# A change to a kernel

A Trainium2 kernel in Tile. Each change is traced through the code before it is run; then its result is given, and at the end why.

## The inputs

From the reference program:

~~~python
D_MODEL = 1024
BATCH = 1
SEQ = 2048
DEPTH = 1
D_MIX = D_MODEL
HEAD_DIM = 64
A_WIDTH = D_MIX // 4
A_BLOCKS = A_WIDTH // HEAD_DIM
A_BLOCK = HEAD_DIM
CONV_W = 4
LRU_C = 8.0
B_WIDTH = 3 * D_MIX // 8
B_HEADS = B_WIDTH // HEAD_DIM
B_DK = HEAD_DIM
B_DV = HEAD_DIM
B_FDIM = B_HEADS * B_DK
CHUNK = 64
C_WIDTH = D_MIX - A_WIDTH - B_WIDTH
C_HEADS = C_WIDTH // HEAD_DIM
C_HEAD = HEAD_DIM
C_LORA_W = 64
C_LORA_A = 64
C_LORA_G = 128
C_COLS = 3 * C_WIDTH + C_LORA_W + C_LORA_A + C_LORA_G
P_SIZES = (A_WIDTH, A_WIDTH, B_FDIM, B_FDIM, B_WIDTH, B_WIDTH, C_COLS)
P_WIDTH = 2 * A_WIDTH + 2 * B_FDIM + 2 * B_WIDTH + C_COLS
D_FF = -(-8 * D_MODEL // (3 * 256)) * 256
NORM_EPS = 1e-6
GN_EPS = 64e-5
kernel_name = 'hybrid_rglru_hgrn2_rwkv7_block'
_first_inputs = setup_inputs
_narrow_inputs = setup_inputs
~~~

The reference program's inputs, by name, type and shape:

~~~text
x: float32 [1, 2048, 1024]
c: float32 [1, 1024]
norm1_g: float32 [1, 1024]
norm2_g: float32 [1, 1024]
ada_w: float32 [1, 1024, 6144]
ada_b: float32 [1, 6144]
w_in: float32 [1, 1024, 3456]
conv_w: float32 [1, 4, 256]
conv_b: float32 [1, 256]
rg_w: float32 [1, 4, 64, 64]
rg_b: float32 [1, 256]
ig_w: float32 [1, 4, 64, 64]
ig_b: float32 [1, 256]
lru_lam: float32 [1, 256]
hgrn_lb: float32 [1, 384]
rwkv_mu: float32 [1, 1408]
rwkv_w0: float32 [1, 384]
rwkv_w_up: float32 [1, 64, 384]
rwkv_a0: float32 [1, 384]
rwkv_a_up: float32 [1, 64, 384]
rwkv_g_up: float32 [1, 128, 384]
rwkv_k_k: float32 [1, 384]
rwkv_k_a: float32 [1, 384]
rwkv_r_k: float32 [1, 6, 64]
rwkv_lnx_w: float32 [1, 384]
rwkv_lnx_b: float32 [1, 384]
mix_beta: float32 [1, 1024]
w_out: float32 [1, 1024, 1024]
ffn_w_gate: float32 [1, 1024, 2816]
ffn_w_up: float32 [1, 1024, 2816]
ffn_w_down: float32 [1, 2816, 1024]
final_g: float32 [1024]
~~~

## The kernel

This version passes the check below.

~~~python
from contextlib import contextmanager
from itertools import chain, islice, zip_longest
import numpy as np
import concourse.bass as bass
import concourse.tile as tile
from concourse import mybir
from concourse._compat import with_exitstack
F = mybir.dt.float32
R = mybir.dt.float32r
I8 = mybir.dt.int8
AF = mybir.ActivationFunctionType
OP = mybir.AluOpType
PSUM = bass.MemoryType.PSUM
T = 2048
D = 1024
FF = 2816
TB = 512
KC = D // 128
NB = T // TB
NF = FF // 128
NIN = 27
NCH = TB // 64
NG = TB // 128
EPS = 1e-6
GN_EPS = 64e-5
DEC = 0.6065306597126334
PCOLS = {}
IN_ORDER = (25, 26, 19, 16, 22, 7, 4, 10, 13, 0, 2, 20, 17, 23, 8, 5, 11, 14, 1, 3, 21, 18, 24, 9, 6, 12, 15)
def _param_cols():
    n = 0
    for name, k in (("c", 8), ("n1", 8), ("n2", 8), ("ada_b", 48), ("conv_w", 8), ("conv_b", 2), ("rg_b", 2),
                    ("ig_b", 2), ("lam", 2), ("lb", 3), ("mu", 11), ("w0", 3), ("a0", 3), ("k_k", 3), ("k_a", 3),
                    ("r_k", 3), ("lnx_w", 3), ("lnx_b", 3), ("beta", 8), ("final_g", 8)):
        PCOLS[name] = (n, n + k)
        n += k
    return n
NPAR = _param_cols()
@with_exitstack
def hybrid_kernel(ctx, tc, x, par, ada_w, w_in, rgw, igw, w_up, a_up, g_up, w_out,
                  w_gate, w_upf, w_down, cst, msk, out):
    nc = tc.nc
    V, A, G, PE, SP = nc.vector, nc.scalar, nc.gpsimd, nc.tensor, nc.sync
    cp = ctx.enter_context(tc.tile_pool(name="cp", bufs=1))
    dp = ctx.enter_context(tc.tile_pool(name="dp", bufs=1))
    mp = ctx.enter_context(tc.tile_pool(name="mp", bufs=1))
    pp = ctx.enter_context(tc.tile_pool(name="pp", bufs=1, space=PSUM))
    clock = {"feed": 0, "mix": 1000000, "dense": 2000000}
    @contextmanager
    def level(name):
        outer = tc.cur_priority
        tc.cur_priority = clock[name]
        yield
        clock[name] = tc.cur_priority
        tc.cur_priority = outer
    def act(o, i, f=AF.Copy, **k):
        return A.activation(o, i, f, **k)
    def stt(o, a, s, b, op0, op1):
        return V.scalar_tensor_tensor(o, a, s, b, op0=op0, op1=op1)
    def ts(o, a, s1, s2, op0, op1):
        return V.tensor_scalar(o, a, s1, s2, op0=op0, op1=op1)
    NBUF = {"tr": 10, "th": 8}
    def tile_of(tag, dt=F):
        return mp.tile([128, 520], dt, name=tag, bufs=NBUF[tag])
    def tr_():
        return tile_of("tr")[:, 0:TB]
    def tr65_():
        return tile_of("tr").rearrange("p (c t) -> p c t", t=65)
    def th_():
        return tile_of("th")[:, 0:TB]
    def bank(tag, bufs):
        return pp.tile([128, 512], F, name=tag, bufs=bufs)
    def pm_():
        return bank("pm", 2)
    def ph_():
        return bank("ph", 2)
    def xs_():
        return dp.tile([128, TB], F, name="xs", bufs=11)
    def parts_():
        return dp.tile([128, TB], R, name="hh", bufs=16), dp.tile([128, TB], R, name="hl", bufs=16)
    P = cp.tile([128, NPAR], F, name="P")
    SP.dma_start(P, par)
    def pc(name, i=0):
        a, b = PCOLS[name]
        assert a + i < b
        return P[:, a + i:a + i + 1]
    def pcs(name):
        a, b = PCOLS[name]
        return P[:, a:b]
    C = mp.tile([128, 384 + 520], F, name="C")
    SP.dma_start(C, cst[:, 128:])
    ident = C[:, 0:128]
    cen = C[:, 128:256]
    gmask = C[:, 256:384]
    d0 = C[:, 384:904]
    M = mp.tile([128, 6, TB // 2], I8, name="M")
    def raw_w(src):
        w = dp.tile([128, TB], F, name="wr", bufs=3)
        SP.dma_start(w[:, :src.shape[1]], src)
        return w
    for l in range(0, 6, 2):
        V.tensor_copy(M[:, l:l + 2, :].rearrange("p l t -> p (l t)"), raw_w(msk[:, l * TB // 2:l * TB // 2 + TB]))
    cs = cp.tile([128, 8], F, name="cs")
    act(cs, pcs("c"), AF.Sigmoid)
    V.tensor_mul(cs, cs, pcs("c"))
    ab = PCOLS["ada_b"][0]
    Q = cp.tile([128, 80], F, name="Q")
    A1, B1 = Q[:, 64:72], Q[:, 72:80]
    aones = cp.tile([128, 128], R, name="aones")
    V.memset(aones.bitcast(F), 1.0)
    bones = cp.tile([128, 128], R, name="bones")
    V.tensor_copy(bones, raw_w(cst[:, 0:128])[:, 0:128])
    ones = cp.tile([128, 128], F, name="ones")
    V.memset(ones, 1.0)
    epsc = cp.tile([128, 3], F, name="epsc")
    V.memset(epsc[:, 0:1], EPS)
    V.memset(epsc[:, 1:2], GN_EPS)
    V.memset(epsc[:, 2:3], 1e-12)
    eps_n, eps_g, eps_k = epsc[:, 0:1], epsc[:, 1:2], epsc[:, 2:3]
    Q2 = cp.tile([128, 32], F, name="Q2")
    omu, nkk, oka, lb, olb = Q[:, 0:11], Q[:, 11:14], Q[:, 14:17], Q[:, 17:20], Q[:, 20:23]
    sp, nsp8, sp8 = Q[:, 24:26], Q[:, 26:28], Q[:, 28:30]
    s1, s2, s3 = Q[:, 32:35], Q[:, 35:38], Q[:, 38:41]
    A2, B2, G1, G2 = Q2[:, 0:8], Q2[:, 8:16], Q2[:, 16:24], Q2[:, 24:32]
    ts(omu, pcs("mu"), -1.0, 1.0, OP.mult, OP.add)
    ts(nkk, pcs("k_k"), -1.0, None, OP.mult, OP.bypass)
    ts(oka, pcs("k_a"), -1.0, 1.0, OP.mult, OP.add)
    V.tensor_sub(s1, pcs("lb"), pcs("lb"))
    act(s1, s1, AF.Exp)
    V.reciprocal(s2, s1)
    V.tensor_mul(s1, s1, s2)
    V.tensor_sub(lb, s1, s1)
    ts(olb, lb, -1.0, 1.0, OP.mult, OP.add)
    act(s1[:, 0:2], pcs("lam"), AF.Abs)
    act(s1[:, 0:2], s1[:, 0:2], AF.Exp, scale=-1.0)
    ts(s2[:, 0:2], s1[:, 0:2], 1.0, None, OP.add, OP.bypass)
    act(s3[:, 0:2], s2[:, 0:2], AF.Ln)
    ts(s2[:, 0:2], s2[:, 0:2], -1.0, None, OP.add, OP.bypass)
    ts(sp, s2[:, 0:2], 0.0, None, OP.is_equal, OP.bypass)
    V.tensor_add(s2[:, 0:2], s2[:, 0:2], sp)
    V.tensor_add(s3[:, 0:2], s3[:, 0:2], sp)
    V.reciprocal(s2[:, 0:2], s2[:, 0:2])
    V.tensor_mul(s3[:, 0:2], s3[:, 0:2], s2[:, 0:2])
    V.tensor_mul(s3[:, 0:2], s3[:, 0:2], s1[:, 0:2])
    ts(s2[:, 0:2], pcs("lam"), -1.0, 0.0, OP.mult, OP.max)
    V.tensor_add(sp, s2[:, 0:2], s3[:, 0:2])
    ts(nsp8, sp, -8.0, None, OP.mult, OP.bypass)
    ts(sp8, sp, 8.0, None, OP.mult, OP.bypass)
    wau = mp.tile([128, 384], F, name="wau")
    SP.dma_start(wau[0:64], w_up)
    SP.dma_start(wau[64:128], a_up)
    gup = mp.tile([128, 384], F, name="gup")
    SP.dma_start(gup, g_up)
    rgt = mp.tile([128, 2, 128], F, name="rgt")
    igt = mp.tile([128, 2, 128], F, name="igt")
    for j in range(2):
        SP.dma_start(rgt[:, j, :], rgw[j])
        SP.dma_start(igt[:, j, :], igw[j])
    ADA = {0: B1, 1: A1, 2: G1, 3: B2, 4: A2, 5: G2}
    def ada_tile(w, part, half, k):
        c = part * D + half * 512
        SP.dma_start(w, ada_w[k * 128:(k + 1) * 128, c:c + 512])
    def ada_scale(part):
        if part in (1, 4):
            dst = ADA[part]
            stt(dst, dst, 1.0, pcs("n1" if part == 1 else "n2"), OP.add, OP.mult)
    def ada_pe(part, half, tile):
        h = slice(half * 4, half * 4 + 4)
        dst, o = ADA[part], ab + part * 8
        p = ph_()
        for k in range(KC):
            w = tile()
            ada_tile(w, part, half, k)
            for j in range(4):
                PE.matmul(p[:, j:j + 1], w[:, j * 128:(j + 1) * 128], cs[:, k:k + 1], start=(k == 0 and j == 0),
                          stop=False, skip_group_check=True)
            yield
        V.tensor_add(dst[:, h], p[:, 0:4], P[:, o:o + 8][:, h])
    def ada_dve(part, half, tile):
        h = slice(half * 4, half * 4 + 4)
        dst, o = ADA[part], ab + part * 8
        with level("feed"):
            acc = xs_()
        for k in range(KC):
            with level("feed"):
                w = tile()
                ada_tile(w, part, half, k)
                if k:
                    stt(acc, w, cs[:, k:k + 1], acc, OP.mult, OP.add)
                else:
                    ts(acc, w, cs[:, k:k + 1], None, OP.mult, OP.bypass)
            yield
        with level("feed"):
            p = bank("pd", 2)
            for j in range(4):
                PE.matmul(p[:, j:j + 1], acc[:, j * 128:(j + 1) * 128], ones[:, 0:1], start=(j == 0), stop=False,
                          skip_group_check=True)
            V.tensor_add(dst[:, h], p[:, 0:4], P[:, o:o + 8][:, h])
    def ada_rest():
        for part in range(2, 6):
            for half in range(2):
                yield from ada_dve(part, half, lambda: dp.tile([128, TB], F, name="wr", bufs=3))
            with level("feed"):
                ada_scale(part)
    def split(src, hi, lo):
        act(hi, src)
        G.tensor_sub(lo, src, hi.bitcast(F))
    def split_v(src, hi, lo):
        act(hi, src)
        V.tensor_sub(lo, src, hi.bitcast(F))
    def w_parts():
        return dp.tile([128, TB], R, name="wh", bufs=4), dp.tile([128, TB], R, name="wl", bufs=4)
    def load_w(src, fn):
        ws = []
        with level("feed"):
            for c in range(0, src.shape[1], TB):
                n = min(TB, src.shape[1] - c)
                w = raw_w(src[:, c:c + n])
                hi, lo = w_parts()
                fn(w[:, :n], hi[:, :n], lo[:, :n])
                ws.append((hi, lo))
        return ws
    def project(h, ws):
        p = bank("pd", 2)
        n, tot = 0, 3 * len(h)
        with level("dense"):
            for k, (hh, hl) in enumerate(h):
                wh, wl = ws[k // 4]
                c = slice((k % 4) * 128, (k % 4 + 1) * 128)
                for a, b in ((wh, hh), (wh, hl), (wl, hh)):
                    PE.matmul(p, a[:, c], b, start=(n == 0), stop=(n == tot - 1))
                    n += 1
        return p
    def blocksum(src, p, tag):
        hi = tile_of(tag, R)[:, 0:TB]
        lo = tile_of(tag, R)[:, 0:TB]
        split_v(src, hi, lo)
        PE.matmul(p, bones, hi, start=True, stop=False)
        return p, PE.matmul(p, bones, lo, start=False, stop=True)
    def order(i, j):
        tc.add_manual_dep(i.ins, j.ins.name,
                          mybir.DependencyInfo(mybir.DependencyClass.NoSync, mybir.DependencyReason.DATA),
                          reason="order")
    def rsqrt_of(r, p, scale, eps):
        p, mm = p
        table = A.preload_act_table_set("natural_log_exp_and_others")
        order(table, mm)
        order(act(r, p, AF.Ln, scale=scale, bias=eps), table)
        act(r, r, AF.Exp, scale=-0.5)
        return r
    def square_sum(s, t):
        q = xs_()
        act(q, t, AF.Square)
        if s is None:
            return q
        V.tensor_add(s, s, q)
        return s
    def rstd_of(s):
        hi, lo = w_parts()
        split_v(s, hi, lo)
        p = bank("pd", 2)
        PE.matmul(p, aones, hi, start=True, stop=False)
        mm = PE.matmul(p, aones, lo, start=False, stop=True)
        r = dp.tile([128, TB], F, name="rstd", bufs=2)
        return rsqrt_of(r, (p, mm), 1.0 / D, eps_n)
    def load_x(src, b, k):
        t = xs_()
        SP.dma_start(t, src[k, :, b * TB:(b + 1) * TB])
        return t
    def x_stats(bs, step):
        for b in bs:
            s = None
            for k in range(KC):
                with level("feed"):
                    s = square_sum(s, load_x(x, b, k))
                if k % step == step - 1:
                    yield
            with level("feed"):
                RS[b] = rstd_of(s)
    def make_h(xt, rs, gain, shift):
        hs = []
        def low(k, t, hi, lo):
            stt(lo, t, shift[:, k:k + 1], hi.bitcast(F), OP.add, OP.subtract)
            hs.append((hi, lo))
        todo = []
        for k in range(KC):
            t = xs_()
            stt(t, xt(k), gain[:, k:k + 1], rs, OP.mult, OP.mult)
            hi, lo = parts_()
            act(hi, t, AF.Identity, bias=shift[:, k:k + 1])
            todo.append((k, t, hi, lo))
            if k > 1:
                low(*todo.pop(0))
        for a in todo:
            low(*a)
        return hs
    pcar = cp.tile([128, 11], F, name="pcar")
    V.memset(pcar, 0.0)
    Hc = cp.tile([128, 3, 64], F, name="Hc")
    V.memset(Hc, 0.0)
    pd = tc.dram_tile([NIN, 128, T], F, name="pd")
    yd = tc.dram_tile([KC, 128, T], F, name="yd")
    def load_p(t, c, b):
        SP.dma_start(t, pd[c, :, b * TB:(b + 1) * TB])
        return t
    def shifted(b, i, t):
        p = tile_of("tr")
        V.tensor_copy(p[:, 7:8], pcar[:, i:i + 1])
        load_p(p[:, 8:520], 16 + i, b)
        V.tensor_copy(pcar[:, i:i + 1], p[:, 519:520])
        act(t, p[:, 8:520], AF.Copy, scale=omu[:, i:i + 1])
        stt(t, p[:, 7:519], pc("mu", i), t, OP.mult, OP.add)
        return t
    def lora(b):
        t1 = mp.tile([128, TB], F, name="l1", bufs=1)
        shifted(b, 9, t1)
        act(t1[0:64], t1[0:64], AF.Tanh)
        t2 = mp.tile([128, TB], F, name="l2", bufs=1)
        shifted(b, 10, t2)
        act(t2, t2, AF.Sigmoid)
        return t1, t2
    HD = ((slice(0, 64), slice(64, 128)), (slice(64, 128), slice(0, 64)))
    def after(i, j):
        tc.add_manual_dep(i.ins, j.ins.name,
                          mybir.DependencyInfo(mybir.DependencyClass.NoSync, mybir.DependencyReason.DATA),
                          reason="a whole-array product between two row tiles")
    def c64(t):
        return t.rearrange("p (c t) -> p c t", t=64)
    def rwkv(b, pr, lr):
        cols = slice(pr * 128, (pr + 1) * 128)
        l1, l2 = lr
        k = shifted(b, 3 + pr, tr_())
        pz = pm_()
        PE.matmul(pz, wau[0:64, cols], l1[0:64], start=True, stop=True)
        sc = tr65_()
        V.memset(sc[:, :, 0:1], 0.0)
        act(sc[:, :, 1:65], c64(pz), AF.Sigmoid, bias=pc("w0", pr))
        pz = pm_()
        PE.matmul(pz, wau[64:128, cols], l1[64:128], start=True, stop=True)
        a = tr_()
        act(a, pz, AF.Sigmoid, bias=pc("a0", pr))
        cum = tr65_()
        V.tensor_tensor_scan(cum.rearrange("p c t -> p (c t)"), d0, sc.rearrange("p c t -> p (c t)"), 0.0,
                             op0=OP.mult, op1=OP.add)
        E = tr65_()
        act(E, cum, AF.Exp, scale=-DEC)
        Ei = tr_()
        act(c64(Ei), cum[:, :, 1:65], AF.Exp, scale=DEC)
        sq = tr_()
        act(sq, k, AF.Square, scale=pc("k_k", pr))
        rn = rsqrt_of(sq, blocksum(sq, pm_(), "tr"), 1.0, eps_k)
        kap = tr_()
        stt(kap, k, nkk[:, pr:pr + 1], rn, OP.mult, OP.mult)
        KG = mp.tile([128, 2, NCH, 128], F, name="KG", bufs=1)
        BK = mp.tile([128, NCH, 128], F, name="BK", bufs=1)
        GB = mp.tile([128, NCH, 128], F, name="GB", bufs=1)
        VS = mp.tile([128, 2, NCH, 64], F, name="VS", bufs=1)
        for e in range(2):
            s, o = HD[e]
            V.tensor_mul(KG[s, e, :, 0:64], c64(kap)[s], E[s, :, 0:64])
        stt(kap, kap, -1.0, a, OP.mult, OP.mult)
        for e in range(2):
            s, o = HD[e]
            V.tensor_mul(BK[s, :, e * 64:e * 64 + 64], c64(kap)[s], c64(Ei)[s])
        ts(a, a, pc("k_a", pr), oka[:, pr:pr + 1], OP.mult, OP.add)
        V.tensor_mul(k, k, a)
        for e in range(2):
            s, o = HD[e]
            V.tensor_mul(BK[s, :, 64 - e * 64:128 - e * 64], c64(k)[s], c64(Ei)[s])
        r = shifted(b, pr, tr_())
        for e in range(2):
            s, o = HD[e]
            V.tensor_mul(KG[s, e, :, 64:128], c64(r)[s], E[s, :, 1:65])
        we = mp.tile([128, NCH], F, name="we", bufs=2)
        V.tensor_copy(we, E[:, :, 64])
        stt(r, r, pc("r_k", pr), k, OP.mult, OP.mult)
        v = shifted(b, 6 + pr, tr_())
        pb, _ = blocksum(r, pm_(), "tr")
        p = pm_()
        for g in range(NG):
            PE.matmul(p[:, g * 128:(g + 1) * 128], v[:, g * 128:(g + 1) * 128], cen, start=True, stop=True)
        p4 = p.rearrange("p (g v) -> p g v", v=128)
        for e in range(2):
            s, o = HD[e]
            for par in range(2):
                src = p4[par * 64:par * 64 + 64, :, e * 64:e * 64 + 64]
                if e:
                    V.tensor_copy(VS[o, e, par:NCH:2, :], src)
                else:
                    act(VS[o, e, par:NCH:2, :], src)
        bonus = v
        V.tensor_mul(bonus, v, pb)
        for q in range(0, NCH, 4):
            for e in range(2):
                s, o = HD[e]
                p = pm_()
                for c in range(q, q + 4):
                    PE.matmul(p[:, (c - q) * 128:(c - q + 1) * 128], BK[s, c, :], KG[s, e, c, :], start=True, stop=True)
                pv = p.rearrange("p (c t) -> p c t", t=128)
                V.tensor_mul(GB[s, q:q + 4, :], pv[s], gmask[s, None, :].to_broadcast([64, 4, 128]))
                V.tensor_mul(KG[o, e, q:q + 4, :], pv[o], gmask[o, None, :].to_broadcast([64, 4, 128]))
        for q in range(0, NCH, 4):
            p = pm_()
            for c in range(q, q + 4):
                PE.transpose(p[:, (c - q) * 128:(c - q + 1) * 128], BK[:, c, :], ident)
            act(BK[:, q:q + 4, :], p.rearrange("p (c t) -> p c t", t=128))
        nd = tc.dram_tile([128, NCH, 64], F, name=f"nd{b}_{pr}")
        SP.dma_start(nd, GB[:, :, 0:64])
        NL = mp.tile([32, 32, 32], F, name="NL", bufs=1)
        for blk in range(4):
            b2 = blk % 2
            SP.dma_start(NL[blk * NCH:(blk + 1) * NCH],
                         nd[32 * blk:32 * blk + 32, :, 32 * b2:32 * b2 + 32].rearrange("j c i -> c j i"))
        V.memset(NL.rearrange("p a b -> p (a b)")[:, 0:1024:33], 1.0)
        for j in range(1, 31):
            n = 31 - j
            tmp = mp.tile([32, 240], F, name="ftmp", bufs=1)
            tv = tmp[:, :n * j].rearrange("p (c i) -> p c i", i=n)
            V.tensor_mul(tv, NL[:, 0:j, j:j + 1].to_broadcast([32, j, n]),
                         NL[:, j:j + 1, j + 1:32].to_broadcast([32, j, n]))
            V.tensor_add(NL[:, 0:j, j + 1:32], NL[:, 0:j, j + 1:32], tv)
        xd = tc.dram_tile([32, 32, 32], F, name=f"xd{b}_{pr}")
        SP.dma_start(xd, NL)
        for blk in range(4):
            b2 = blk % 2
            SP.dma_start(GB[32 * blk:32 * blk + 32, :, 32 * b2:32 * b2 + 32],
                         xd[blk * NCH:(blk + 1) * NCH].rearrange("l c i -> c l i"))
        XT = tr_().rearrange("p (two c t) -> p two c t", two=2, t=32)
        X1, TTt = XT[:, 0], XT[:, 1]
        for e in range(2):
            lo, up = slice(64 * e, 64 * e + 32), slice(64 * e + 32, 64 * e + 64)
            for c in range(NCH):
                V.transpose(X1[lo, c, :], GB[lo, c, 0:32])
            p = pm_()
            pv = p.rearrange("p (c t) -> p c t", t=64)
            for c in range(NCH):
                PE.matmul(pv[up, c, 0:32], GB[lo, c, 32:64], X1[lo, c, :], start=True, stop=True)
            V.tensor_copy(TTt[up], pv[up, :, 0:32])
            p = pm_()
            pv = p.rearrange("p (c t) -> p c t", t=64)
            for c in range(NCH):
                PE.matmul(pv[lo, c, 0:32], TTt[up, c, :], GB[up, c, 32:64], start=True, stop=True)
            V.tensor_copy(GB[lo, :, 32:64], pv[lo, :, 0:32])
        for e in range(2):
            s, o = HD[e]
            V.tensor_copy(VS[s, e, 0, :], Hc[s, pr, :])
        py = bank("py", 1)
        for c in range(NCH):
            pcn = pp.tile([128, 3, 64], F, name="pc", bufs=1)
            for e in range(2):
                s, o = HD[e]
                PE.matmul(pcn[s, 0, :], KG[:, e, c, 0:64], VS[:, e, c, :], start=True, stop=True)
            hw = mp.tile([128, 64], F, name="hw", bufs=2)
            w = we[:, c:c + 1]
            for e in range(2):
                s, o = HD[e]
                act(hw[s], VS[s, e, c, :], AF.Copy, scale=w[s])
            rs = mp.tile([128, 64], F, name="rs", bufs=2)
            V.tensor_copy(rs, pcn[:, 0, :])
            prev = None
            for e in range(2):
                s, o = HD[e]
                i1 = PE.matmul(pcn[s, 1, :], GB[s, c, 0:64], rs[s], start=True, stop=True)
                if prev is not None:
                    after(i1, prev)
                prev = PE.matmul(py[s, c * 64:c * 64 + 64], VS[:, e, c, :], KG[:, e, c, 64:128], start=(c == 0),
                                 stop=False, skip_group_check=True)
                after(prev, i1)
            V.tensor_copy(VS[0:64, 0, c, :], pcn[0:64, 1, :])
            V.tensor_copy(VS[64:128, 1, c, :], pcn[64:128, 1, :])
            last = None
            for e in range(2):
                s, o = HD[e]
                i1 = PE.matmul(py[s, c * 64:c * 64 + 64], VS[s, e, c, :], GB[s, c, 64:128], start=False, stop=True,
                               skip_group_check=True)
                i2 = PE.matmul(pcn[s, 2, :], BK[:, c, e * 64:e * 64 + 64], VS[:, e, c, :], start=True, stop=True)
                after(i2, i1)
                if last is not None:
                    after(i1, last)
                last = i2
            for e in range(2):
                s, o = HD[e]
                dst = VS[s, e, c + 1, :] if c + 1 < NCH else Hc[s, pr, :]
                stt(dst, pcn[s, 2, :], w[s], hw[s], OP.mult, OP.add)
        y = tr_()
        act(y, py)
        sq = tr_()
        act(sq, y, AF.Square)
        rn = rsqrt_of(sq, blocksum(sq, pm_(), "tr"), 1.0 / 64, eps_g)
        V.tensor_mul(y, y, rn)
        ts(y, y, pc("lnx_w", pr), pc("lnx_b", pr), OP.mult, OP.add)
        V.tensor_add(y, y, bonus)
        pg = pm_()
        PE.matmul(pg, gup[:, cols], l2, start=True, stop=True)
        stt(y, pg, pc("beta", 5 + pr), y, OP.mult, OP.mult)
        SP.dma_start(yd[5 + pr, :, b * TB:(b + 1) * TB], y)
    Sc = cp.tile([128, 3, 64], F, name="Sc")
    V.memset(Sc, 0.0)
    def hgrn(b, pr):
        p = load_p(th_(), 7 + pr, b)
        f = th_()
        act(f, p, AF.Sigmoid)
        k = th_()
        act(k, p, AF.Sigmoid, scale=-1.0)
        ts(f, f, olb[:, pr:pr + 1], lb[:, pr:pr + 1], OP.mult, OP.add)
        ts(k, k, olb[:, pr:pr + 1], None, OP.mult, OP.bypass)
        p = load_p(th_(), 4 + pr, b)
        q = th_()
        stt(q, p, 0.125, f, OP.mult, OP.mult)
        qk = th_()
        stt(qk, p, 0.125, k, OP.mult, OP.mult)
        v = load_p(th_(), 10 + pr, b)
        pb, _ = blocksum(qk, ph_(), "th")
        od = qk
        V.tensor_mul(od, v, pb)
        VS = mp.tile([128, 2, NCH, 64], F, name="VS2", bufs=1)
        AQ = mp.tile([128, 2, NCH, 64], F, name="AQ", bufs=1)
        p = ph_()
        for g in range(NG):
            PE.transpose(p[:, g * 128:(g + 1) * 128], v[:, g * 128:(g + 1) * 128], ident)
        p4 = p.rearrange("p (g v) -> p g v", v=128)
        for e in range(2):
            s, o = HD[e]
            for par in range(2):
                act(VS[o, e, par:NCH:2, :], p4[par * 64:par * 64 + 64, :, e * 64:e * 64 + 64])
        dl = th_()
        dv, off = f, 0
        for l in range(6):
            w = 1 << l
            nb = TB // (2 * w)
            qv = q.rearrange("p (n two w) -> p n two w", two=2, w=w)
            kv = k.rearrange("p (n two w) -> p n two w", two=2, w=w)
            ev = dv.rearrange("p (n two) -> p n two", two=2)
            p = ph_(), ph_()
            nc_ = 32 // w
            for c in range(NCH):
                for e in range(2):
                    s, o = HD[e]
                    PE.matmul(p[e][o, c * 32:c * 32 + 32], k[s, c * 64:c * 64 + 64],
                              qv[s, c * nc_:(c + 1) * nc_, 1, :], start=True, stop=True)
            for e in range(2):
                s, o = HD[e]
                if l == 0:
                    V.memset(AQ[o, e], 0.0)
                A_ = AQ[o, e].rearrange("p c t -> p (c t)").rearrange("p (n two w) -> p n two w", two=2, w=w)
                V.copy_predicated(A_[:, :, 1, :], M[o, l, :].rearrange("p (n w) -> p n w", w=w),
                                  p[e][o, 0:TB // 2].rearrange("p (n w) -> p n w", w=w))
            V.tensor_mul(qv[:, :, 1, :], qv[:, :, 1, :], ev[:, :, 0:1].to_broadcast([128, nb, w]))
            G.tensor_mul(kv[:, :, 0, :], kv[:, :, 0, :], ev[:, :, 1:2].to_broadcast([128, nb, w]))
            nd = dl[:, off:off + nb]
            G.tensor_mul(nd, ev[:, :, 0], ev[:, :, 1])
            dv, off = nd, off + nb
        for e in range(2):
            s, o = HD[e]
            act(AQ[s, e], c64(q)[s])
        KT = c64(th_())
        p = ph_()
        for g in range(NG):
            PE.transpose(p[:, g * 128:(g + 1) * 128], k[:, g * 128:(g + 1) * 128], ident)
        p4 = p.rearrange("p (g v) -> p g v", v=128)
        for e in range(2):
            s, o = HD[e]
            for par in range(2):
                act(KT[o, par:NCH:2, :], p4[par * 64:par * 64 + 64, :, e * 64:e * 64 + 64])
        for e in range(2):
            s, o = HD[e]
            p = ph_()
            for c in range(NCH):
                PE.matmul(p[s, c * 64:c * 64 + 64], KT[o, c, :], VS[o, e, c, :], start=True, stop=True)
            V.tensor_copy(VS[s, e, 0, :], Sc[s, pr, :])
            for c in range(NCH):
                dst = VS[s, e, c + 1, :] if c + 1 < NCH else Sc[s, pr, :]
                stt(dst, VS[s, e, c, :], dv[s, c:c + 1], p[s, c * 64:c * 64 + 64], OP.mult, OP.add)
        po = ph_()
        for e in range(2):
            s, o = HD[e]
            for c in range(NCH):
                PE.matmul(po[s, c * 64:c * 64 + 64], VS[:, e, c, :], AQ[:, e, c, :], start=True, stop=True)
        V.tensor_add(od, od, po)
        sq = th_()
        act(sq, od, AF.Square)
        rn = rsqrt_of(sq, blocksum(sq, ph_(), "th"), 1.0 / 64, eps_n)
        V.tensor_mul(od, od, rn)
        p = load_p(th_(), 13 + pr, b)
        sg = th_()
        act(sg, p, AF.Sigmoid)
        V.tensor_mul(sg, p, sg)
        stt(od, od, pc("beta", 2 + pr), sg, OP.mult, OP.mult)
        SP.dma_start(yd[2 + pr, :, b * TB:(b + 1) * TB], od)
    ccar = cp.tile([128, 2, 3], F, name="ccar")
    V.memset(ccar, 0.0)
    hcar = cp.tile([128, 2], F, name="hcar")
    V.memset(hcar, 0.0)
    def rglru(b, j):
        up = tile_of("th")
        V.tensor_copy(up[:, 5:8], ccar[:, j, :])
        load_p(up[:, 8:520], j, b)
        V.tensor_copy(ccar[:, j, :], up[:, 517:520])
        up = up[:, 5:520]
        u = th_()
        ts(u, up[:, 0:TB], pc("conv_w", j), pc("conv_b", j), OP.mult, OP.add)
        for i in range(1, 4):
            stt(u, up[:, i:i + TB], pc("conv_w", 2 * i + j), u, OP.mult, OP.add)
        p = ph_()
        PE.matmul(p, rgt[:, j, :], u, start=True, stop=True)
        r = th_()
        act(r, p, AF.Sigmoid, bias=pc("rg_b", j))
        p = ph_()
        PE.matmul(p, igt[:, j, :], u, start=True, stop=True)
        i_ = th_()
        act(i_, p, AF.Sigmoid, bias=pc("ig_b", j))
        V.tensor_mul(u, u, i_)
        th = i_
        act(th, r, AF.Tanh, scale=sp8[:, j:j + 1])
        a = th_()
        act(a, r, AF.Exp, scale=nsp8[:, j:j + 1])
        act(r, a, AF.Square)
        stt(th, r, 1.0, th, OP.add, OP.mult)
        act(th, th, AF.Sqrt)
        if b == 0:
            V.memset(th[:, 0:1], 1.0)
        V.tensor_mul(u, u, th)
        y = th_()
        V.tensor_tensor_scan(y, a, u, hcar[:, j:j + 1], op0=OP.mult, op1=OP.add)
        V.tensor_copy(hcar[:, j:j + 1], y[:, TB - 1:TB])
        p = load_p(th_(), 2 + j, b)
        g = th_()
        act(g, p, AF.Square)
        ts(g, g, 0.044715, 1.0, OP.mult, OP.add)
        V.tensor_mul(g, p, g)
        act(g, g, AF.Sigmoid, scale=1.5957691216057308)
        V.tensor_mul(g, p, g)
        V.tensor_mul(y, y, g)
        sq = th_()
        act(sq, y, AF.Square)
        rn = rsqrt_of(sq, blocksum(sq, ph_(), "th"), 1.0 / 64, eps_n)
        stt(y, y, pc("beta", j), rn, OP.mult, OP.mult)
        SP.dma_start(yd[j, :, b * TB:(b + 1) * TB], y)
    def w_in_products(h, cols, side):
        for n, c in enumerate(cols):
            ws = load_w(w_in[c], split if len(h) > 1 else split_v)
            for i, b in enumerate(h):
                p = project(h[b], ws)
                with level("feed"):
                    t = xs_()
                    if (n + i) % 2:
                        act(t, p)
                    else:
                        V.tensor_copy(t, p)
                    SP.dma_start(pd[c, :, b * TB:(b + 1) * TB], t)
                next(side, None)
    def mixers(b):
        with level("mix"):
            lr = lora(b)
            rwkv(b, 0, lr)
            hgrn(b, 0)
            rglru(b, 0)
            rwkv(b, 1, lr)
            hgrn(b, 1)
            rglru(b, 1)
            rwkv(b, 2, lr)
            hgrn(b, 2)
    def load_y(b):
        ys = []
        for k in range(KC):
            t = load_x(yd, b, k)
            y = parts_()
            split(t, *y)
            ys.append(y)
        return ys
    def w_out_products(b, ys, before):
        x1, s = [], None
        for d in range(KC):
            ws = load_w(w_out[d], split)
            t = load_x(x, b, d)
            p = project(ys, ws)
            stt(t, p, G1[:, d:d + 1], t, OP.mult, OP.add)
            if d == 0:
                before()
            s = square_sum(s, t)
            x1.append(t)
        return x1, rstd_of(s)
    def ffn_up(h, f):
        p = project(h, load_w(w_gate[f], split))
        t = xs_()
        act(t, p, AF.Silu)
        p = project(h, load_w(w_upf[f], split))
        V.tensor_mul(t, p, t)
        g = parts_()
        split(t, *g)
        return g
    def ffn(b, x1, rs):
        h = make_h(lambda k: x1[k], rs, A2, B2)
        gs, s, ys = [], None, None
        for f0 in range(0, NF, 4):
            n = min(4, NF - f0)
            while len(gs) < min(f0 + n + (2 if f0 + n + 2 >= NF else 1), NF):
                gs.append(ffn_up(h, len(gs)))
            if len(gs) == NF and ys is None and b + 1 < NB:
                ys = load_y(b + 1)
            for d in range(KC):
                p = project(gs[f0:f0 + n], load_w(w_down[d][:, f0 * 128:(f0 + n) * 128], split))
                stt(x1[d], p, G2[:, d:d + 1], x1[d], OP.mult, OP.add)
                if f0 + n == NF:
                    s = square_sum(s, x1[d])
        def final_norm():
            rs = rstd_of(s)
            for d in range(KC):
                stt(x1[d], x1[d], pc("final_g", d), rs, OP.mult, OP.mult)
                SP.dma_start(out[d, :, b * TB:(b + 1) * TB], x1[d])
        return ys, final_norm
    def drain(it):
        for _ in it:
            pass
    RS = {}
    with level("feed"):
        xt, xsum = [], None
        for k in range(KC):
            xt.append(load_x(x, 0, k))
            xsum = square_sum(xsum, xt[k])
        RS[0] = rstd_of(xsum)
        drain(zip_longest(ada_pe(1, 0, tr_), ada_dve(0, 0, th_), ada_dve(1, 1, tr_), ada_dve(0, 1, th_)))
        ada_scale(1)
    def norm1(b):
        with level("feed"):
            return make_h((lambda k: xt[k]) if b == 0 else (lambda k: load_x(x, b, k)), RS.pop(b), A1, B1)
    side = ada_rest()
    NT = 4
    for b0 in range(0, NB, 2):
        h = {b0: norm1(b0)}
        if b0 + 1 < NB:
            nh = 8 if b0 == 0 else 3
            head, rest = IN_ORDER[:nh], IN_ORDER[nh:-NT]
            ahead = x_stats([b0 + 1] if b0 == 0 else [], 2)
            w_in_products(h, head, chain(ahead, side))
            drain(ahead)
            h1 = {b0 + 1: norm1(b0 + 1)}
            w_in_products(h1, head, side)
            h.update(h1)
            ahead = x_stats(range(b0 + 2, min(b0 + 4, NB)), 1)
            w_in_products(h, rest, chain(islice(side, 16), ahead, side))
            drain(ahead)
            w_in_products({b0: h[b0]}, IN_ORDER[-NT:], side)
            w_in_products(h1, IN_ORDER[-NT:], side)
        else:
            w_in_products(h, IN_ORDER, side)
    drain(side)
    mixers(0)
    with level("feed"):
        ys, before = load_y(0), lambda: None
    for b in range(NB):
        if b + 1 < NB:
            mixers(b + 1)
        with level("feed"):
            ys, before = ffn(b, *w_out_products(b, ys, before))
    before()
def _arrays(inputs):
    f = {k: np.asarray(v) for k, v in inputs.items()}
    cols = {"c": f["c"], "n1": f["norm1_g"], "n2": f["norm2_g"], "ada_b": f["ada_b"], "conv_w": f["conv_w"],
            "conv_b": f["conv_b"], "rg_b": f["rg_b"], "ig_b": f["ig_b"], "lam": f["lru_lam"], "lb": f["hgrn_lb"],
            "mu": f["rwkv_mu"], "w0": f["rwkv_w0"], "a0": f["rwkv_a0"], "k_k": f["rwkv_k_k"], "k_a": f["rwkv_k_a"],
            "r_k": f["rwkv_r_k"], "lnx_w": f["rwkv_lnx_w"], "lnx_b": f["rwkv_lnx_b"], "beta": f["mix_beta"],
            "final_g": f["final_g"]}
    par = np.concatenate([cols[n].reshape(-1, 128) for n in PCOLS], axis=0).T
    def chunks(w):
        k, n = w.shape
        return w.reshape(k // 128, 128, n // 128, 128).transpose(2, 1, 0, 3).reshape(n // 128, 128, k)
    def diag(w):
        o = np.zeros((2, 128, 128), w.dtype)
        for j in range(2):
            o[j, :64, :64] = w[2 * j]
            o[j, 64:, 64:] = w[2 * j + 1]
        return o
    cst = np.zeros((128, 512 + 520), np.float32)
    i = np.arange(128)
    same = (i[:, None] // 64 == i[None, :] // 64).astype(np.float32)
    cst[:, 128:256] = np.eye(128)
    cst[:, 0:128] = same
    cst[:, 256:384] = np.eye(128) - same / 64
    s, t = (i % 64)[:, None], np.arange(64)[None, :]
    cst[:, 384:448] = s < t
    cst[:, 448:512] = s <= t
    cst[:, 512:] = (np.arange(520) % 65 != 0)[None, :]
    msk = []
    for l in range(6):
        m = ((s < t) & (((s ^ t) >> l) == 1)).reshape(128, 64 >> (l + 1), 2, 1 << l)[:, :, 1, :].reshape(128, 1, 32)
        msk.append(np.tile(m, (1, NCH, 1)).reshape(128, TB // 2))
    msk = np.concatenate(msk, axis=1).astype(np.float32)
    a = {"x": f["x"][0].T.reshape(KC, 128, T), "par": par, "ada_w": f["ada_w"][0],
         "w_in": chunks(f["w_in"][0]), "rgw": diag(f["rg_w"][0]), "igw": diag(f["ig_w"][0]),
         "w_up": f["rwkv_w_up"][0], "a_up": f["rwkv_a_up"][0], "g_up": f["rwkv_g_up"][0], "w_out": chunks(f["w_out"][0]),
         "w_gate": chunks(f["ffn_w_gate"][0]), "w_upf": chunks(f["ffn_w_up"][0]), "w_down": chunks(f["ffn_w_down"][0]),
         "cst": cst, "msk": msk}
    return {k: np.ascontiguousarray(v) for k, v in a.items()}
def kernel(**inputs):
    import concourse.bacc as bacc
    from concourse.bass_utils import run_bass_kernel_spmd
    nc = bacc.Bacc("TRN2", target_bir_lowering=False, num_devices=1)
    arrays = {f"in_{k}": v for k, v in _arrays(inputs).items()}
    args = [nc.dram_tensor(k, v.shape, mybir.dt.from_np(v.dtype), kind="ExternalInput").ap()
            for k, v in arrays.items()]
    args.append(nc.dram_tensor("out", (KC, 128, T), F, kind="ExternalOutput").ap())
    with tile.TileContext(nc) as tc:
        hybrid_kernel(tc, *args)
    r = run_bass_kernel_spmd(nc, [arrays], core_ids=[0])
    return np.ascontiguousarray(r.results[0]["out"].reshape(D, T).T).reshape(1, T, D)
~~~

## The check

Each version is built for the chip and then run in the instruction-level simulator with its race detector on. The run must end, and the outputs must be finite and agree with the reference within bounds. A version can fail by a data race, a semaphore race, a deadlock, NaN or inf, wrong values, a read of memory that it has not written, or a refusal by the build. The simulator fills memory that was never written with NaN and refuses most reads of bytes that still belong to an earlier tile. Tile gives a tile its slot at its first write; tiles of one tag take their slots in the order in which the code first writes them, while other ready work may be reordered; a deadlock over slots is found when the kernel is built.

## Change 1, to the kernel above

~~~diff
--- before.py
+++ after.py
@@ -201,6 +201,7 @@
                 yield from ada_dve(part, half, lambda: dp.tile([128, TB], F, name="wr", bufs=3))
             with level("feed"):
                 ada_scale(part)
+    ALL, HALVES = slice(0, TB), (slice(0, TB // 2), slice(TB // 2, TB))
     def split(src, hi, lo):
         act(hi, src)
         G.tensor_sub(lo, src, hi.bitcast(F))
@@ -219,15 +220,15 @@
                 fn(w[:, :n], hi[:, :n], lo[:, :n])
                 ws.append((hi, lo))
         return ws
-    def project(h, ws):
-        p = bank("pd", 2)
+    def project(h, ws, sl=ALL):
+        p = bank("pd", 2)[:, sl]
         n, tot = 0, 3 * len(h)
         with level("dense"):
             for k, (hh, hl) in enumerate(h):
                 wh, wl = ws[k // 4]
                 c = slice((k % 4) * 128, (k % 4 + 1) * 128)
                 for a, b in ((wh, hh), (wh, hl), (wl, hh)):
-                    PE.matmul(p, a[:, c], b, start=(n == 0), stop=(n == tot - 1))
+                    PE.matmul(p, a[:, c], b[:, sl], start=(n == 0), stop=(n == tot - 1))
                     n += 1
         return p
     def blocksum(src, p, tag):
@@ -239,29 +240,32 @@
     def order(i, j):
         tc.add_manual_dep(i.ins, j.ins.name,
                           mybir.DependencyInfo(mybir.DependencyClass.NoSync, mybir.DependencyReason.DATA),
-                          reason="order")
+                          reason="order of issue")
     def rsqrt_of(r, p, scale, eps):
         p, mm = p
-        table = A.preload_act_table_set("natural_log_exp_and_others")
+        table = A.preload_act_table_set("natural_log")
         order(table, mm)
         order(act(r, p, AF.Ln, scale=scale, bias=eps), table)
         act(r, r, AF.Exp, scale=-0.5)
         return r
-    def square_sum(s, t):
-        q = xs_()
-        act(q, t, AF.Square)
+    def square_sum(s, t, sl=ALL):
+        q = dp.tile([128, TB], F, name="sum", bufs=1) if s is None else xs_()
+        act(q[:, sl], t[:, sl], AF.Square)
         if s is None:
             return q
-        V.tensor_add(s, s, q)
+        V.tensor_add(s[:, sl], s[:, sl], q[:, sl])
         return s
-    def rstd_of(s):
+    def rstd_of(s, sl=ALL, r=None):
         hi, lo = w_parts()
-        split_v(s, hi, lo)
-        p = bank("pd", 2)
+        hi, lo = hi[:, sl], lo[:, sl]
+        split_v(s[:, sl], hi, lo)
+        p = bank("pd", 2)[:, sl]
         PE.matmul(p, aones, hi, start=True, stop=False)
         mm = PE.matmul(p, aones, lo, start=False, stop=True)
-        r = dp.tile([128, TB], F, name="rstd", bufs=2)
-        return rsqrt_of(r, (p, mm), 1.0 / D, eps_n)
+        if r is None:
+            r = dp.tile([128, TB], F, name="rstd", bufs=2)
+        rsqrt_of(r[:, sl], (p, mm), 1.0 / D, eps_n)
+        return r
     def load_x(src, b, k):
         t = xs_()
         SP.dma_start(t, src[k, :, b * TB:(b + 1) * TB])
@@ -276,17 +280,18 @@
                     yield
             with level("feed"):
                 RS[b] = rstd_of(s)
-    def make_h(xt, rs, gain, shift):
-        hs = []
+    def make_h(xt, rs, gain, shift, sl=ALL, hs=None):
+        hs = [] if hs is None else hs
         def low(k, t, hi, lo):
-            stt(lo, t, shift[:, k:k + 1], hi.bitcast(F), OP.add, OP.subtract)
-            hs.append((hi, lo))
+            stt(lo[:, sl], t[:, sl], shift[:, k:k + 1], hi[:, sl].bitcast(F), OP.add, OP.subtract)
         todo = []
         for k in range(KC):
             t = xs_()
-            stt(t, xt(k), gain[:, k:k + 1], rs, OP.mult, OP.mult)
-            hi, lo = parts_()
-            act(hi, t, AF.Identity, bias=shift[:, k:k + 1])
+            stt(t[:, sl], xt(k)[:, sl], gain[:, k:k + 1], rs[:, sl], OP.mult, OP.mult)
+            if k == len(hs):
+                hs.append(parts_())
+            hi, lo = hs[k]
+            act(hi[:, sl], t[:, sl], AF.Identity, bias=shift[:, k:k + 1])
             todo.append((k, t, hi, lo))
             if k > 1:
                 low(*todo.pop(0))
@@ -669,7 +674,7 @@
         return ys
     def w_out_products(b, ys, before):
         x1, s = [], None
-        for d in range(KC):
+        for d in range(KC - NHALF):
             ws = load_w(w_out[d], split)
             t = load_x(x, b, d)
             p = project(ys, ws)
@@ -678,23 +683,37 @@
                 before()
             s = square_sum(s, t)
             x1.append(t)
-        return x1, rstd_of(s)
-    def ffn_up(h, f):
-        p = project(h, load_w(w_gate[f], split))
-        t = xs_()
-        act(t, p, AF.Silu)
-        p = project(h, load_w(w_upf[f], split))
-        V.tensor_mul(t, p, t)
-        g = parts_()
-        split(t, *g)
-        return g
-    def ffn(b, x1, rs):
-        h = make_h(lambda k: x1[k], rs, A2, B2)
-        gs, s, ys = [], None, None
+        rs, h = None, None
+        for sl in HALVES:
+            for d in range(KC - NHALF, KC):
+                ws = load_w(w_out[d], split)
+                if len(x1) == d:
+                    x1.append(load_x(x, b, d))
+                t = x1[d]
+                p = project(ys, ws, sl)
+                stt(t[:, sl], p, G1[:, d:d + 1], t[:, sl], OP.mult, OP.add)
+                square_sum(s, t, sl)
+            rs = rstd_of(s, sl, rs)
+            h = make_h(lambda k: x1[k], rs, A2, B2, sl, h)
+        return x1, h
+    def ffn_up(h, fs, parts=(ALL,)):
+        ws = [(load_w(w_gate[f], split), load_w(w_upf[f], split)) for f in fs]
+        ts_ = [xs_() for f in fs]
+        gs = [parts_() for f in fs]
+        for sl in parts:
+            for (wg, wu), t, (hi, lo) in zip(ws, ts_, gs):
+                p = project(h, wg, sl)
+                act(t[:, sl], p, AF.Silu)
+                p = project(h, wu, sl)
+                V.tensor_mul(t[:, sl], p, t[:, sl])
+                split(t[:, sl], hi[:, sl], lo[:, sl])
+        return gs
+    def ffn(b, x1, h):
+        gs, s, ys = ffn_up(h, (0, 1), HALVES), None, None
         for f0 in range(0, NF, 4):
             n = min(4, NF - f0)
             while len(gs) < min(f0 + n + (2 if f0 + n + 2 >= NF else 1), NF):
-                gs.append(ffn_up(h, len(gs)))
+                gs += ffn_up(h, (len(gs),))
             if len(gs) == NF and ys is None and b + 1 < NB:
                 ys = load_y(b + 1)
             for d in range(KC):
@@ -725,6 +744,7 @@
             return make_h((lambda k: xt[k]) if b == 0 else (lambda k: load_x(x, b, k)), RS.pop(b), A1, B1)
     side = ada_rest()
     NT = 4
+    NHALF = 3
     for b0 in range(0, NB, 2):
         h = {b0: norm1(b0)}
         if b0 + 1 < NB:
~~~

### Trace

1. The hunks, in order.
 - `ALL, HALVES` are added: slices 0:512, 0:256 and 256:512.
 - `project` takes `sl` and slices its `pd` bank and the moving operand.
 - `order` has a new reason string. `rsqrt_of` preloads `"natural_log"`.
 - `square_sum` puts the first square of a sum in a new tag `sum`, bufs=1, and slices its operands.
 - `rstd_of` takes `sl` and an optional `r` in tag `rstd`.
 - `make_h` takes `sl` and a list `hs` to refill.
 - `w_out_products` does d=0..4 whole, then d=5..7 once per half, and builds `h` itself.
 - `ffn_up` takes several f and several column parts. `ffn` starts with `ffn_up(h, (0, 1), HALVES)`.
 - `NHALF = 3` is set before the main loop.

2. `project(..., sl)`. Is a half-bank output legal? The result is `[128, 256]` fp32 inside one 2 KiB bank, at byte 0 or 1024. Each call makes its own `pd` tile, so the two halves do not share an accumulation group. The first matmul has `start=(n == 0)`, and the readers (`stt(t[:, sl], p, ...)`) take the same 256-column view. Shapes agree: `a[:, c]` is 128x128, and `b[:, sl]` is 128x256.

3. `"natural_log"`. Does `AF.Exp` after `AF.Ln` then read a wrong table? The Trainium skill's ScalarE page says a compiler pass puts a load before every activation that needs one, and an extra switch costs time only. Whether this exact set name is known to the builder is not shown in the printed lines; no verdict is rested on it.

4. Tag `sum`, one slot. Can two sums be live together? At the start, `xsum` is read last by `rstd_of(xsum)` before any `x_stats`. `x_stats` handles one b at a time and ends each with `RS[b] = rstd_of(s)`, so b=2 is finished before b=3 starts. In the FFN, `s` is created at the last f0 group and read in `final_norm`. That runs as `before()` at d == 0 of the next `w_out_products`, printed ahead of `s = square_sum(s, t)`, so the old sum is read before the new one is first written. Inside `w_out_products`, the sum is last read by the second `rstd_of(s, sl, rs)`, and `ffn` makes its own long after. The one slot suffices.

5. Are sum columns right per half? At the first half's `rstd_of`, columns 0:256 hold d=0..4 (whole) plus d=5..7 of that half: eight terms. The second half likewise. `r` is created once in the first half and passed back as `rs`, so both halves of it are written before use. `make_h` in half 0 reads only `x1[k][:, 0:256]`, all written.

6. Tags `hh`/`hl`, 16 slots. During `w_out_products`, `ys` holds 8 and stays needed for the second half, while `make_h` of half 0 first-writes 8 more: 16 exactly. `gs` for f=0,1 asks for the 17th and 18th. Those wait on `ys`, whose last readers are the half 1 products printed earlier, so they are freed.

7. Tag `xs`, 11 slots. `x1` holds 8. `make_h` has up to three `t` outstanding, which makes 11, and each is freed by its `low`. In `ffn_up` two more tiles make 10. At the handover to the next b, the old 8 plus the new `t` of d=0 make 9 until `final_norm` has stored the old ones. This fits.

8. `wh`/`wl`, `bufs=4`, in `w_out_products`: each `load_w(w_out[d], split)` covers 1024 columns, so it makes two pairs, and these are consumed by one `project`. The halves load their weights again, so d=5 in half 1 is two new pairs of tiles. `rstd_of` takes one pair in turn. No tile outlives later ones here.

9. `wh`/`wl` in `ffn_up(h, (0, 1), HALVES)`. The line `ws = [(load_w(w_gate[f], split), load_w(w_upf[f], split)) for f in fs]` makes, at two pairs per matrix: gate 0 = pairs 1,2; up 0 = 3,4; gate 1 = 5,6; up 1 = 7,8. That is eight pairs against four slots, and the diff leaves `name="wh", bufs=4` alone. Question: can pairs 1 to 4 be freed before pair 5 is needed? Uses run `for sl in parts:` outside and the f loop inside:
 - half 0: gate 0 (1,2), up 0 (3,4), gate 1 (5,6), up 1 (7,8);
 - half 1: gate 0 (1,2) again, and so on.
 Pair 1's last reader is therefore the half 1 gate 0 product.

10. Could the scheduler run half 1 of gate 0 ahead of half 0 of gate 1 and break this? Each `project` first-writes a new tile of tag `pd`. Numbered from the start of this call, half 0 uses pd tiles 1..4 and half 1 gate 0 uses pd tile 5. Tiles of one tag are first written in code order, so pd tile 5 comes after pd tile 3, which is half 0 gate 1. The chain is:
 - pd tile 3's first column block needs weight pair 5;
 - pair 5's first write needs the slot of one of pairs 1..4;
 - each of those needs a half 1 product of gate 0 or up 0, in pd tile 5 or 6;
 - these are first written only after pd tile 3.
 The cycle is closed on every schedule. Two `pd` slots or more would not alter that order.

11. Later calls `ffn_up(h, (len(gs),))` hold two matrices, 4 pairs, with one part; these fit. The failure lies in the first call, reached at b=0.

12. Weighing: the halves' arithmetic, the `sum` slot and the operands all close. The eight live weight pairs in four slots are certain to block, and Tile finds a slot deadlock at build. The only competing doubt is the set name, which the printed lines do not condemn. The forecast is a deadlock over the `wh`/`wl` slots.

Verdict before the run: it deadlocks (chance of passing: 3 in 100).

### Result

The version deadlocked.

~~~text
DeadlockException: Deadlock detected!
Tile wh_10151 (needed by I-10153, InstActivation from kernel.py::56) is waiting for a slot of tag 'wh' (without tag= or offset=, a tile's tag is its name) of pool 'dp' (bufs=4); all of that tag's slots are held by wh_10127, wh_10133, wh_10139, wh_10145.
Tile wr_10167 (needed by I-10168, InstDMACopy from kernel.py::98) is waiting for a slot of tag 'wr' (without tag= or offset=, a tile's tag is its name) of pool 'dp' (bufs=3); all of that tag's slots are held by wr_10149, wr_10155, wr_10161.
If the tiles on a line above must be live at the same time, raise bufs= for their tag or give some of them another tag.
  line 822, in kernel: with tile.TileContext(nc) as tc:
~~~

## Trying a fix

Steps 9 to 11 found this fault: wh_10151 is pair 5, gate 1's first; wh_10127, wh_10133, wh_10139 and wh_10145 are pairs 1 to 4, held for half 1. The wr_10167 wait follows behind it. Weights must be loaded per half, as w_out_products does.

~~~diff
--- before.py
+++ after.py
@@ -698,12 +698,11 @@
         return x1, h
     def ffn_up(h, fs, parts=(ALL,)):
-        ws = [(load_w(w_gate[f], split), load_w(w_upf[f], split)) for f in fs]
         ts_ = [xs_() for f in fs]
         gs = [parts_() for f in fs]
         for sl in parts:
-            for (wg, wu), t, (hi, lo) in zip(ws, ts_, gs):
-                p = project(h, wg, sl)
+            for f, t, (hi, lo) in zip(fs, ts_, gs):
+                p = project(h, load_w(w_gate[f], split), sl)
                 act(t[:, sl], p, AF.Silu)
-                p = project(h, wu, sl)
+                p = project(h, load_w(w_upf[f], split), sl)
                 V.tensor_mul(t[:, sl], p, t[:, sl])
                 split(t[:, sl], hi[:, sl], lo[:, sl])
~~~

Each matrix now takes two weight pairs, read by one project and then free, so four slots suffice and no pair spans both halves. No tile is added: xs stays at 10 of 11, and gs still waits only for ys, whose readers come earlier. The halves and both f remain. The remaining doubt is a fault that the deadlock hid, such as the unproven set name "natural_log" or a half-column dependency. Chance of passing: 84 in 100.

The patched version passed the check.

The run confirms that loading inside the halves ends the cycle, so the patch cures the fault; the patched version was not run on a chip. It keeps both f values and both halves, but gives up one load serving both: each of those four matrices is loaded and split twice. "No tile is added" holds only for tiles live at once; the first call now makes sixteen weight pairs, not eight. "Weights must be loaded per half" is too strict: the message also offers a higher `bufs=` or another tag, which was not tried here.

## Why change 1 failed

The rule comes from the description of the check: tiles of one tag are first written in code order, and a deadlock over slots is found at build. A slot is free only after its tile's last access, which for a weight pair here is its last reader. Before the change, `ffn_up` took one f and loaded each matrix directly ahead of the single `project` that read it, so no weight pair had to outlive a later one's first write.

On a chip. The build stops while the instructions are being ordered, so no program exists and nothing reaches a chip.

The trace in hindsight. Steps 9 and 10 decided it and hold: eight pairs, four slots, and the order of the `pd` tiles closing the cycle. The message also shows a block on `wr`, three slots, which the trace did not name; it is a consequence of the same cycle.

Step 3 left open whether `"natural_log"` is a known set name and rested nothing on it. The patched version keeps that line, so the build accepts it. The pass also agrees with steps 4, 5 and 6 on the single `sum` slot, the half sums and the 16 `hh`/`hl` slots, since the patch leaves those lines as they were.

To carry over. When a change makes tiles of one tag live longer, as by hoisting loads out of a loop, count the tiles that must be live at once against `bufs` of their tag, and follow which first write each release waits on.
